# A change to a kernel

A Trainium2 kernel in raw Bass. Each change is traced through the code before it is run; then its result is given, and at the end why.

## The inputs

From the reference program:

~~~python
D_MODEL = 1024
BATCH = 1
SEQ = 512
DEPTH = 1
CHUNK = 64
POOL_WIDTH = 1024
POOL_WINDOWS = (2, 4, 8, 16)
POOL_GROUPS = len(POOL_WINDOWS)
POOL_GROUP_WIDTH = POOL_WIDTH // POOL_GROUPS
HGRN_WIDTH = 1024
HGRN_EXPAND = 128
HGRN_HEADS = HGRN_WIDTH // HGRN_EXPAND
HGRN_HEAD_V = HGRN_WIDTH // HGRN_HEADS
MIX_WIDTH = POOL_WIDTH + HGRN_WIDTH
IN_WIDTH = 2 * POOL_WIDTH + 4 * HGRN_WIDTH
EPS = 1e-6
GRID_W = 64
CTX_LEN = 256
D_MIX = D_MODEL
C_CONV = D_MIX // 2
CONV_K = 31
N_HEADS = 8
QK_NOPE = 64
QK_ROPE = 32
V_DIM = 64
Q_LORA = 384
KV_LORA = 256
D_FF = 2816
FFN_K = 3
Q_BLOCK = 128
ROPE_THETA = 10000.0
LN_EPS = 1e-5
ALPHA = (2 * DEPTH) ** 0.25
BETA = (8 * DEPTH) ** -0.25
D_IN = 2 * C_CONV + Q_LORA + KV_LORA + QK_ROPE
SOFTMAX_SCALE = (QK_NOPE + QK_ROPE) ** -0.5
_drawn_inputs = setup_inputs
def setup_inputs(seed=0):
    out = dict(first_inputs(seed))
    for name, value in second_inputs(seed + 1).items():
        if name != "x":
            out[name + "_2"] = value
    return out
def setup_inputs(seed=0):
    import zlib
    import numpy as np
    out = dict(_drawn_inputs(seed))
    spreads = {}
    factors = {'ada_b': 4.357,
     'pool_scale': 5.366,
     'hgrn_norm_w': 4.186,
     'norm_post_w': 3.524,
     'ctx_2': 7.958,
     'b_ada_2': 3.485,
     'conv_dw_b_2': 8.0,
     'conv_ln_g_2': 7.4,
     'conv_ln_b_2': 40.026,
     'q_norm_g_2': 8.0,
     'kv_norm_g_2': 8.0,
     'b_o_2': 5.389,
     'ln1_b_2': 2.683,
     'ffn_dw_b_2': 8.0,
     'b_down_2': 5.698,
     'ln2_b_2': 2.823}
    for name, (base, spread) in spreads.items():
        noise = np.random.default_rng([zlib.crc32(name.encode()), seed]).standard_normal(out[name].shape)
        drawn = base * np.exp(spread * noise) if base else spread * noise
        out[name] = __import__('jax').numpy.asarray(drawn.astype(out[name].dtype))
    for name, factor in factors.items():
        out[name] = (out[name] * factor).astype(out[name].dtype)
    return out
~~~

## The kernel

This version passes the check below. Parts that the changes do not touch are left out, as marked.

~~~python
import numpy as np
from contextlib import ExitStack
import concourse.bass as bass
from concourse import mybir
F32 = mybir.dt.float32
F32R = mybir.dt.float32r
U8 = mybir.dt.uint8
ALU = mybir.AluOpType
ACTF = mybir.ActivationFunctionType
AX = mybir.AxisListType
MUL, ADD, SUB = ALU.mult, ALU.add, ALU.subtract
S = 512
D = 1024
EPS1 = 1e-6
EPS2 = 1e-5
# ... lines 16 to 25 left out
def stream_layout():
# ... lines 27 to 59 left out
    def rows(name, *tiles):
        w(*[(name, 0, r0, 2, [(c, 512)]) for r0, c in tiles])
# ... lines 62 to 102 left out
        self.handle, self.n, self.at = handle, 0, {}
# ... lines 104 to 106 left out
    def then_inc(self, sem, *names, by=1):
        sem.n += by
        for name in names:
            if self.ins is None:
                assert name not in sem.at, name
                sem.at[name] = sem.n
            assert sem.at[name] == sem.n, name
        if self.ins is not None:
            self.ins.then_inc(sem.handle, by)
        return self
class Eng:
    def __init__(self, e):
        self.e, self.seen = e, {}
    def wait_ge(self, sem, name=None):
        if self.e is None:
            return
        if isinstance(sem, tuple):
            if name is not None:
                having = [z for z in sem if name in z.at]
                assert having, name
                for z in having:
                    self.wait_ge(z, name)
            return
        value = sem.n if name is None else sem.at[name]
        if self.seen.get(id(sem), 0) < value:
            self.e.wait_ge(sem.handle, value)
            self.seen[id(sem)] = value
    def put(self, fn):
        return Op(None if self.e is None else fn(self.e))
# ... lines 136 to 139 left out
    def mm(self, o, l, r, start, stop, skip=False):
        return self.put(lambda e: e.matmul(o, l, r, start=start, stop=stop, skip_group_check=skip))
# ... lines 142 to 147 left out
    def act(self, o, i, f, bias=0.0, scale=1.0, acc=None):
        if acc is not None:
            return self.put(lambda e: e.activation(o, i, f, bias=bias, scale=scale, accum_out=acc))
        if f == ACTF.Copy:
            return self.put(lambda e: e.activation(o, i, f))
        return self.put(lambda e: e.activation(o, i, f, bias=bias, scale=scale))
    def copy(self, o, i):
        return self.act(o, i, ACTF.Copy)
    def tt(self, o, a, b, op):
        return self.put(lambda e: e.tensor_tensor(o, a, b, op))
    def ts(self, o, a, s1, s2, o1, o2=None):
        if s2 is None:
            return self.put(lambda e: e.tensor_scalar(o, a, s1, None, o1))
        return self.put(lambda e: e.tensor_scalar(o, a, s1, s2, o1, o2))
    def stt(self, o, a, s, b, o1, o2):
        return self.put(lambda e: e.scalar_tensor_tensor(out=o, in0=a, scalar=s, in1=b, op0=o1, op1=o2))
    def dot(self, o, a, b, op, acc, scale=1.0, init=0.0):
# ... lines 165 to 168 left out
    def memset(self, o, v):
        return self.put(lambda e: e.memset(o, v))
# ... lines 171 to 184 left out
    def take(self, name, at=None):
# ... lines 186 to 191 left out
    def of(self, name):
        return self.bufs[self.no.get(name, 0)]
LAY = stream_layout()
OFFS, at_ = [], 0
BLOCKS = []
# ... lines 197 to 220 left out
B_POOL, B_OUT, B_IN2, B_O, B_UP, B_DOWN = 32, 54, 72, 100, 108, 152
# ... lines 222 to 241 left out
class Sems:
    def __init__(self, nc, ctx):
        def sem(name):
            return Sem(ctx.enter_context(nc.semaphore(name)))
        self.par, self.idn, self.msk, self.cs = sem("s_par"), sem("s_idn"), sem("s_msk"), sem("s_cs")
        self.c = sem("s_c")
        self.x = [sem(f"s_x{i}") for i in range(4)]
        self.ctx, self.crow, self.out = sem("s_ctx"), sem("s_crow"), sem("s_out")
        self.vec, self.row = sem("s_vec"), sem("s_row")
        self.raw = [sem(f"s_raw{i}") for i in range(NRAW)]
        self.early = [sem(f"s_early{i}") for i in range(NEARLY)]
        self.p_blk = sem("p_blk")
        self.p_sm = sem("p_sm")
        self.a_w, self.v_w = sem("a_w"), sem("v_w")
        self.a_ev, self.v_ev = sem("a_ev"), sem("v_ev")
        self.a_ax, self.v_ax = sem("a_ax"), sem("v_ax")
        self.a_h, self.v_h = sem("a_h"), sem("v_h")
        self.v_ada = sem("v_ada")
        self.a_s, self.v_s, self.g_s = sem("a_s"), sem("v_s"), sem("g_s")
# ... lines 261 to 267 stand in the diff
    for z in (sems.par, sems.idn, sems.msk, sems.cs, sems.c, sems.x, sems.ctx, sems.crow, sems.out, sems.vec, sems.row, sems.raw, sems.early, sems.p_blk, sems.p_sm,
              sems.a_w, sems.v_w, sems.a_ev, sems.v_ev, sems.a_ax, sems.v_ax, sems.a_h, sems.v_h, sems.v_ada,
              sems.a_s, sems.v_s, sems.g_s, sems.v_st, sems.a_st, sems.g_acc, sems.g_cv, sems.v_cv, sems.a_cv, sems.added):
        out += z if isinstance(z, list) else [z]
# ... lines 272 to 276 left out
def build_in(nc, ctx, A, out, consts, masks):
    def sb(name, shape, dt=F32, c=ctx):
        return c.enter_context(nc.sbuf_tensor(name, shape, dt))
    S_ = Sems(nc, ctx)
    EV, AX = (S_.a_ev, S_.v_ev), (S_.a_ax, S_.v_ax, S_.v_s, S_.v_h)
    IDN = sb("IDN", [128, 128])
    ONES = sb("ONES", [128, 128])
# ... lines 284 to 290 left out
    XL = sb("XL", [128, 8, S])
    DG = sb("DG", [128, 512])
    PTA = sb("PTA", [128, 1536])
# ... lines 294 to 298 left out
    main, aux = Banks(bank[0:4]), Banks(bank[4:8])
# ... lines 300 to 306 left out
    def newcols(n):
        a = px[0]
        px[0] += n
        assert px[0] <= 256
        return PX[:, a:a + n]
    M1, M2, MC = newcols(24), newcols(48), newcols(16)
# ... lines 313 to 319 stand in the diff
        return SCT[:, 16 * i:16 * i + 16]
    c1 = ExitStack()
# ... lines 322 to 351 left out
    XLT = XL[:, :, :].rearrange("p (i a) n -> p i (a n)", i=4)
# ... lines 353 to 368 left out
    OT = sb("OT", [128, S], F32, c2)
    DGR = [sb(f"DGR{i}", [128, S], F32R, c2) for i in range(2)]
    TMP = sb("TMP", [128, 1024], F32, c2)
# ... lines 372 to 376 left out
    VP = sb("VP", [128, 4, S + 30], F32, c2)
    CV = sb("CV", [128, 4, S], F32, c2)
# ... lines 379 to 381 left out
    CKV = sb("CKV", [128, 2, NKEY], F32, lat)
    KR = sb("KR", [128, NKEY], F32, lat)
# ... lines 384 to 390 stand in the diff
    VGF = VG[:, :, :].rearrange("p t n -> p (t n)")
    GOR, BOR = VGF[:, 0:D], VGF[:, D:2 * D]
    c2.close()
    acts.close()
# ... lines 395 to 400 stand in the diff
    YG = [PTA[:, 512 * i:512 * i + 512] for i in range(3)] + [sb("YG3", [128, S], F32, c3)[:, :]]
    c3.close()
# ... lines 403 to 436 left out
    def y_bank(i, h):
        return main.of(("y", i, h)) if ("y", i, h) in main.no else aux.of(("y", i, h))
    def oy_bank(i, h):
        return main.of(("oy", i, h)) if h == 0 else aux.of(("oy", i, h))
    def tr_bank(q):
        return (main.of(q), S_.a_ev) if q in main.no else (aux.of(q), S_.a_ax)
    def halves_of(l, *tiles):
# ... lines 444 to 465 stand in the diff
        for p, n in places + [("end", 93)]:
            for j, at in GLU_AT.items():
                if p == at and j != ADDED:
                    left[j] = 0
            plan[p] = []
            for _ in range(n):
                if left:
# ... lines 473 to 476 left out
                    if left[j] == 31:
                        del left[j]
# ... lines 479 to 484 stand in the diff
    def heads_at(nb, t):
        at = [(h, tick_of(nb, t) - 16 * h) for h in range(8) if -8 <= tick_of(nb, t) - 16 * h < 23]
        return [(h, s if h else HEAD0.get(s, s)) for h, s in at if h or HEAD0.get(s, s) is not None]
    def sp_prog(e):
        sp = Eng(e)
        def fetch(n):
            was = place(n)[1]
            if was is not None:
# ... lines 493 to 500 left out
            sp.dma(raw_of(n)[:, 0:size], src).then_inc(raw_sem(n), n, by=16)
        for i in range(2):
            sp.dma(XLT[:, 2 * i:2 * i + 2, :], xtok[:, 2 * i:2 * i + 2, :]).then_inc(S_.x[i], "x", by=16)
        item = {b: n for n, b in LAST_BLOCK.items()}
        to_x2, to_ctx = item[57] + 2, item[67]
        for n in range(len(LAY)):
            fetch(n)
            if n == to_x2:
                sp.wait_ge(S_.v_ax, ("dg", 7))
                sp.wait_ge(S_.v_h, ("mix", 3))
                for i in range(2):
                    sp.dma(XT2[:, 2 * i:2 * i + 2, :], xtok[:, 2 * i:2 * i + 2, :]).then_inc(S_.x[2 + i], "x2", by=16)
            if n == to_ctx:
                sp.wait_ge(S_.p_blk, B_OUT + 5)
                sp.wait_ge(S_.v_h, ("d", 0, 1))
                sp.dma(XC[:, :, :], csrc).then_inc(S_.ctx, "ctx", by=16)
        for i in range(4):
            for c in range(2):
                sp.wait_ge(S_.v_s, ("out", i, c))
                cs = slice(512 * c, 512 * c + 512)
                sp.dma(out[i * 128:(i + 1) * 128, cs], XLT[:, i, cs]).then_inc(S_.out, ("out", i, c), by=16)
        sp.wait_ge(S_.out, ("out", 3, 1))
    def pool_prog(e):
        g = Eng(e)
        def power(o, i, n, name):
            g.tt(o, i, NPOW[:, 0:n], ALU.pow).then_inc(S_.g_s, name)
        def clear(h):
            g.wait_ge(*((S_.p_sm, ("kv", h - 1)) if h else (S_.v_h, ("h", 3))))
            g.memset(AT[:, :], 0.0).then_inc(S_.g_s, ("at0", h))
        def total(h, l):
# ... lines 531 to 535 left out
            else:
                g.wait_ge(S_.g_s, ("tot", h, l - 1))
            if l == 8 and h > 1:
                g.wait_ge(S_.v_s, ("ss", h - 2))
            g.tt(totals(h, l), f[:, :, 0:1].rearrange("p n b -> p (n b)"), f[:, :, 1:2].rearrange("p n b -> p (n b)"), MUL)\
                .then_inc(S_.g_s, ("tot", h, l))
        def hgrn(h, step):
# ... lines 543 to 546 left out
            elif step == -6:
                for l in (5, 6, 7, 8):
                    total(h, l)
            elif step == -5:
                clear(h)
            elif step == 15:
                sc = sct(h % 2)
# ... lines 554 to 559 stand in the diff
        power(sct(0)[:, 4:8], sct(0)[:, 8:12], 4, "xd")
        for u in UP:
            g.memset(u[:, 0:16], 0.0).then_inc(S_.g_s)
        for step in range(-8, 0):
            hgrn(0, step)
        for nb in range(4, 32):
# ... lines 566 to 568 left out
        def pool_adds(p, m):
# ... lines 570 to 574 left out
            for i in range(p + 1):
                d, dst = 1 << i, UP[1 + i % 2]
                if i:
                    g.wait_ge(S_.g_s)
                op = g.tt(dst[:, 16:], src[:, 16:], src[:, 16 - d:528 - d], ADD)
                op.then_inc(S_.g_s, ("us", p, m) if i == p else ("us", p, m, i))
# ... lines 581 to 596 left out
        for c in range(2):
            cs = slice(2 * c, 2 * c + 2)
            g.wait_ge(S_.v_s, ("vy", c))
            power(RY[:, cs], VY[:, cs], 2, ("ry", c))
            g.wait_ge(S_.v_s, ("ex", c))
            power(RR[:, cs], EX[:, cs], 2, ("rr", c))
        g.wait_ge(S_.v_s, ("x1", 3))
        g.memset(VP[:, :, 0:15], 0.0)
        g.memset(VP[:, :, S + 15:S + 30], 0.0).then_inc(S_.g_s, "vp")
        g.wait_ge(S_.v_ax, "rk")
        power(RS[:, 8:14], RS[:, 0:6], 6, "prk")
        g.wait_ge(S_.v_ax, "rq")
        power(sct(0)[:, 4:8], sct(0)[:, 0:4], 4, "prq")
# ... lines 610 to 632 stand in the diff
                power(LR[:, lo_:hi], LV[:, lo_:hi], hi - lo_, (stage, "pow", lo_))
    def act_prog(e):
        a = Eng(e)
        def split(nb):
            if nb >= len(BLOCKS):
                return
            n, at, size = BLOCKS[nb]
            a.wait_ge(raw_sem(n), n)
            if nb >= NW:
                a.wait_ge(S_.p_blk, nb - NW)
            lo_ = 512 if nb < NW else 0
            a.copy(WH[nb % NW][:, lo_:size], raw_of(n)[:, at + lo_:at + size]).then_inc(S_.a_w, nb)
        def after(nb):
            split(nb + NW)
            a.wait_ge(S_.p_blk, nb)
        def hgrn(h, step):
            Vb, Kb, Bb, Qb, Gb = head_bufs(h)
            if step == -6:
                a.wait_ge(S_.p_sm, ("vt", h))
                a.copy(Vb, aux.of(("vt", h))).then_inc(S_.a_ax, ("vt", h))
# ... lines 653 to 828 left out
        for p, nb in ((2, 36), (1, 42), (0, 48)):
# ... lines 830 to 849 left out
        def h_tile(stage, k, c, bias, scale):
# ... lines 851 to 858 left out
            a.act(tscr(k, c), bk[:, 256 * (k % 2):256 * (k % 2) + 256], ACTF.Identity, bias=bias[:, k:k + 1],
                  scale=scale[:, k:k + 1]).then_inc(read, (stage, k, c), *[q] * (k % 2))
# ... lines 861 to 873 left out
        for nb in range(B_OUT, B_OUT + 14):
# ... lines 875 to 912 left out
        def ctx_tile(k):
# ... lines 914 to 920 left out
            a.act(tscr(k, 0), (main if k < 6 else aux).of(name)[:, 256 * (k % 2):256 * (k % 2) + 256], ACTF.Identity,
                  bias=MC[:, k:k + 1], scale=SC1C[:, k:k + 1])\
# ... lines 923 to 958 left out
        def glu(j, nb):
            a.wait_ge(S_.p_blk, nb + 1)
            a.wait_ge(S_.g_s, "vp")
            a.act(VP[:, j, 15:15 + S], main.of(("u2", j, 1)), ACTF.Sigmoid).then_inc(S_.a_ev, ("u2", j, 1))
        def tap_product(k):
            x, w = VP[:, ADDED, k:k + S], col("conv_dw_w_2", 4 * k + ADDED)
            if k == 0:
# ... lines 966 to 979 stand in the diff
        a.copy(CKV[:, 0, NCTX:NKEY], main.of(("kv", 0))).then_inc(S_.a_ev, ("kv", 0))
        a.wait_ge(S_.a_ev)
        a.wait_ge(S_.v_h, ("h2", 7, 1))
        a.act(PTA[:, 0:NKEY], CKV[:, 0, :], ACTF.Square).then_inc(S_.a_s, ("kvq", 0))
# ... lines 984 to 989 left out
        a.act(PTA[:, NKEY:2 * NKEY], CKV[:, 1, :], ACTF.Square).then_inc(S_.a_s, ("kvq", 1))
        split(80)
        def latent(m):
            split(77 + m + NW)
            a.wait_ge(S_.p_blk, 77 + m)
# ... lines 995 to 998 left out
            a.act(TMP[:, 512:1024] if m else TMP[:, 0:512], CQ[:, m, :], ACTF.Square).then_inc(S_.a_s, ("cqq", m))
# ... lines 1000 to 1010 left out
        for i in range(3):
            a.wait_ge(S_.p_blk, 76)
            a.copy(KH[i][64:128, :], KR[64:128, :]).then_inc(S_.a_h, ("kr", i))
        split(84)
        split(85)
        glu(1, 80)
# ... lines 1017 to 1034 stand in the diff
                if h > 2:
                    a.wait_ge(S_.p_sm, ("s", h - 3, 5))
                z = main.of(("k", h // 2, part))
# ... lines 1038 to 1044 left out
        def value_tiles(g, q):
            if q < 2:
                a.wait_ge(S_.p_sm, ("v", g, q))
            else:
                a.wait_ge(S_.p_blk, VALUE_BLOCK[g])
# ... lines 1050 to 1056 left out
        def maxima(h, j):
            c = 4 * (h % 2) + j
            a.wait_ge(S_.v_ax, ("mx", h, j))
            if h > 1:
                a.wait_ge(S_.p_sm, ("s", h - 2, 5))
            a.act(DGR[h % 2][:, js(j)], IDN[:, :], ACTF.Identity, scale=NM[:, c:c + 1]).then_inc(S_.a_s, ("dgr", h, j))
        def power_of(h, t):
            s = 6 * h + t
# ... lines 1065 to 1070 stand in the diff
            a.wait_ge(S_.v_s, ("rcp", h))
            if p > 1:
                a.wait_ge(S_.p_sm, ("ot", p - 2))
            for i in range(4):
                c = 65 * i + h % 2
                op = a.act(o[:, 128 * i + 64 * (h % 2):128 * i + 64 * (h % 2) + 64], z[:, c:c + 64], ACTF.Identity,
                           scale=RCP[:, 4 * (h % 2) + i:4 * (h % 2) + i + 1])
            op.then_inc(S_.a_ax, ("ov", h))
        def pair_high(p):
# ... lines 1080 to 1086 stand in the diff
        a.act(ONESR, IDN[:, :], ACTF.Identity, bias=1.0, scale=0.0).then_inc(S_.a_s, "onesr")
        split(91)
        key_high(0)
# ... lines 1090 to 1092 left out
        a.act(NM[:, 8:9], NPOW[:, 0:1], ACTF.Exp).then_inc(S_.a_s)
        maxima(0, 0)
        maxima(0, 1)
        split(92)
        value_tiles(0, 2)
        maxima(0, 2)
        maxima(0, 3)
        split(93)
# ... lines 1101 to 1119 stand in the diff
                    value_tiles(1, (h + t) - 5 if h == 1 else 2)
                if (h, t) == (2, 4):
                    split(VALUE_BLOCK[1] + NW)
# ... lines 1123 to 1144 stand in the diff
                .then_inc(S_.a_s, ("cs", j))
            a.wait_ge(S_.a_s)
            a.copy(MH[:, j, :], CV[:, j, :]).then_inc(S_.a_h, ("m", j))
        def r_square(stage, i, h):
            a.wait_ge(S_.v_st, (stage, "r", i, h))
            a.wait_ge(S_.a_st)
            x = TMP[:, 512:1024] if stage == "o" else YG[3]
            a.act(x, XLT[:, i, 512 * h:512 * h + 512], ACTF.Square, scale=2.0 ** -5, acc=LQ[:, 4 * h + i:4 * h + i + 1])\
                .then_inc(S_.a_st, (stage, "q", i, h))
        for nb in range(B_O + 1, B_O + 4):
# ... lines 1155 to 1162 left out
        h_tile("h3", 0, 0, B2, A2)
        h_tile("h3", 1, 0, B2, A2)
        r_square("o", 3, 1)
        for k in range(2, 8):
            h_tile("h3", k, 0, B2, A2)
        split(B_UP + 3)
        for k in range(8):
            h_tile("h3", k, 1, B2, A2)
        for i in range(3):
            split(B_UP + i + NW)
        for j in range(22):
            ys = [YG[(2 * j + m) % 4] for m in range(2)]
            for m in range(2):
# ... lines 1176 to 1183 left out
                a.act(ys[m], main.of(("up", j, m)), ACTF.Identity, bias=col("ffn_dw_b_2", 22 * m + j),
                      scale=tap(1, 22 * m + j)).then_inc(S_.a_s, ("up", j, m))
# ... lines 1186 to 1193 left out
        for nb in range(B_DOWN, len(BLOCKS) - NW):
# ... lines 1195 to 1205 left out
    def dve_prog(e):
        v = Eng(e)
        def split(nb):
            if nb >= len(BLOCKS):
                return
            n, at, size = BLOCKS[nb]
# ... lines 1212 to 1217 left out
        def dot(n, i, vec):
            _, name, j = LAY[n]
            w = raw_of(n)[:, D * i:D * i + D]
            dst, bias = (M1, "ada_b") if name == "ada_w" else (MC if vec == "cc" else M2, "b_ada_2")
# ... lines 1222 to 1232 left out
        def diag(dst, cols, n, name):
            for j in range(n):
                op = v.ts(dst[:, js(j)], IDN[:, :], cols[:, j:j + 1], None, MUL)
            op.then_inc(S_.v_s, ("diag", name))
# ... lines 1237 to 1294 left out
        def hgrn(h, step):
# ... lines 1296 to 1312 left out
            def sc(l):
                half, blk = (0, 128) if l == 0 else (1 << (l - 1), 1 << l)
                o = AT[:, :].rearrange("p (j n b) -> p j n b", n=128 // blk, b=blk)[:, :, :, half:blk]
                at = 256 * (1 - l % 2)
# ... lines 1317 to 1394 left out
        def pool_mix(p, m, nb):
# ... lines 1396 to 1399 left out
            bks, sem = (main, S_.v_ev) if p else (aux, S_.v_ax)
# ... lines 1401 to 1412 left out
        for nb in range(32, 36):
# ... lines 1414 to 1417 left out
        for p, nb in ((2, 36), (1, 42), (0, 48)):
# ... lines 1419 to 1450 left out
        for nb in range(B_OUT, B_OUT + 14):
# ... lines 1452 to 1493 left out
        def before_second(c):
            cs = slice(2 * c, 2 * c + 2)
            vy, mg, me, md, mx, ry, mm, ex, sq, bx = (z[:, cs] for z in (VY, MG, ME, MD, MX, RY, MM, EX, SQ2, BX))
# ... lines 1497 to 1659 left out
        def maxima(h, j):
            c = 4 * (h % 2) + j
            v.wait_ge(S_.p_sm, ("mx", h, j))
            if h > 1:
                v.wait_ge(S_.a_s, ("dgr", h - 2, j))
            v.maxneg(NM[:, c:c + 1], PB[2 + (j % 2 if h == 0 else 0)][:, 0:NKEY]).then_inc(S_.v_ax, ("mx", h, j), ("mx2", h, j))
# ... lines 1666 to 1672 left out
        def pair_low(p):
            v.wait_ge(S_.a_h, ("m", 4 + p))
            v.tt(ML[:, 4 + p, :], aux.of(("ot", p)), MH[:, 4 + p, :].bitcast(F32), SUB).then_inc(S_.v_h, ("m", 4 + p), ("ot", p))
# ... lines 1676 to 1681 left out
        maxima(0, 0)
        maxima(0, 1)
        split(92)
        maxima(0, 2)
        maxima(0, 3)
        query(1)
        split(93)
        query_low(1)
        for h in range(8):
# ... lines 1691 to 1706 stand in the diff
                    query_low(h + 2)
                if t == 5 and h in (2, 4, 6):
                    pair_low(h // 2 - 1)
# ... lines 1710 to 1746 stand in the diff
            v.wait_ge(S_.v_st)
            v.tt(x, z, gate[:, hs], MUL).then_inc(done, (stage + "y", i, h))
            v.wait_ge(done, (stage + "y", i, h))
            v.dot(XLT[:, i, hs], XLT[:, i, hs], x, ADD, LS[:, 4 * h + i:4 * h + i + 1])\
                .then_inc(S_.v_st, (stage, "r", i, h))
        def ln_cols(stage, lo_, hi):
# ... lines 1753 to 1757 left out
            v.ts(m, m, 1.0 / D, None, MUL).then_inc(S_.v_s)
# ... lines 1759 to 1761 left out
            v.stt(var, LQ[:, cs], EPS2, LQ[:, cs2], ADD, ADD).then_inc(S_.v_s, (stage, "m", lo_))
            v.wait_ge(S_.v_s)
            v.tt(var, var, q, SUB).then_inc(S_.v_s, (stage, "v", lo_))
        def ln_apply(lo_, hi):
            cs = slice(lo_, hi)
            v.wait_ge(S_.g_s, ("o", "pow", lo_))
            v.stt(LT2[:, cs], LM[:, cs], -1.0, LR[:, cs], MUL, MUL).then_inc(S_.v_s)
            v.wait_ge(S_.v_s)
            for i in range(lo_, hi):
                v.ts(XLT[:, i, :], XLT[:, i, :], LR[:, i:i + 1], LT2[:, i:i + 1], MUL, ADD).then_inc(S_.v_s, ("x2", i))
        v.wait_ge(S_.row, "o")
        for i in range(4):
            v.stt(XLT[:, i, :], XLT[:, i, :], ALPHA, BOR, MUL, ADD).then_inc(S_.v_st)
# ... lines 1775 to 1778 left out
        for nb in range(B_O + 1, B_O + 4):
            split(nb + NW)
        def o_residual(i, h):
            tile_done("oy", i, h, B_O + 3, B_O + 7)
# ... lines 1783 to 1806 left out
        for j in range(22):
            ys = [YG[(2 * j + m) % 4] for m in range(2)]
# ... lines 1809 to 1862 left out
        for nb in range(B_DOWN, len(BLOCKS) - NW):
# ... lines 1864 to 1886 left out
    def pe_prog(e):
        pe = Eng(e)
        def take(name, at=None):
# ... lines 1890 to 1893 left out
        def take_aux(name, at=None):
            bk = aux.take(name, at)
            if aux.before(name) is not None:
                pe.wait_ge(AX, aux.before(name))
            return bk
        def sums(bk, src, n, c, first=None, last=True, skip=False):
            for j in range(n):
                op = pe.mm(bk[:, c + j:c + j + 1], src[:, js(j)], ONES[:, 0:1],
                           True if first is None else first and j == 0, last, skip)
            return op
        def spread(name, src, n, ready, bk=None):
            bk = take_aux(name) if bk is None else bk
            pe.wait_ge(S_.v_s, ("diag", ready))
            pe.mm(bk[:, 0:128 * n], ONES[:, :], src[:, 0:128 * n], True, True).then_inc(S_.p_sm, name)
        def tiles(bk, nb, xh, xl, ks, nk, tick=None, first=True, last=True, ready=None, sem=None, w=128, part=None,
                  order=None):
# ... lines 1910 to 1930 left out
        def x_tiles(*ks):
            bks = [take_aux(("xh", k), k % 4) for k in ks]
# ... lines 1933 to 2080 left out
        for p, nb in ((2, 36), (1, 42), (0, 48)):
# ... lines 2082 to 2087 left out
        def rows(bks, nb, xs, first, last, which=range(4), done=True):
            wh, wl = WH[nb % NW], WL[nb % NW]
            pe.wait_ge(S_.v_w, nb)
            for q, (xh, xl, ready) in enumerate(xs):
                cs = slice(512 * q, 512 * q + 512)
                pe.wait_ge(*ready)
                for i in which:
                    op = pe.mm3(bks[i], xh[:, js(i)], xl[:, js(i)], wh[:, cs], wl[:, cs], first and q == 0, last and q == 1)
# ... lines 2096 to 2109 stand in the diff
            return [(*mix_at(kk % 16), (S_.v_h, ("mix", kk % 16))) for kk in (k, k + 1)]
        def turned(name, *cols):
            for n, z in enumerate(cols):
                op = pe.tr(aux.of(name)[0:8, js(n)], z, IDN[:, :])
            op.then_inc(S_.p_sm, name)
        ys = [take(("y", i, 0)) for i in range(3)] + [take_aux(("y", 3, 0))]
        at = aux.no[("y", 3, 0)]
        for n, k in enumerate((4, 6, 8, 2, 10, 12, 14, 0)):
# ... lines 2118 to 2125 left out
        ys = [take(("y", 0, 1))] + [take_aux(("y", i, 1), (at + 4 - i) % 4) for i in (1, 2, 3)]
# ... lines 2127 to 2138 left out
        def turn_tiles(stage, c, src, ready, banks):
            for q, at in banks.items():
                name = stage + "t", q, c
                bk = take(name) if at is None else take_aux(name, at)
                for k in (2 * q, 2 * q + 1):
                    for n in range(2):
                        i = 2 * c + n
                        pe.wait_ge(S_.v_s, (ready, i))
                        op = pe.tr(bk[:, 256 * (k % 2) + 128 * n:256 * (k % 2) + 128 * n + 128], src[:, i, js(k)], IDN[:, :])
                op.then_inc(S_.p_sm, (stage + "t", q, c))
        def halves(first, names, stage, turn):
            bks = [take(name) for name in names]
# ... lines 2151 to 2169 left out
        bk = take("kvc")
# ... lines 2171 to 2201 left out
        for nb in range(82, 86):
            tiles(take(("u2", (nb - 78) // 2, nb % 2)), nb, hh, hl, (), 8)
        def query(h, at=None):
            tiles(take(("q", h), at), QUERY_BLOCK[h], lambda k: CH[:, k, :], lambda k: CL[:, k, :], (), 3,
                  ready=lambda k: ("cq", k))
        def keys(p, at=(None, None)):
# ... lines 2208 to 2211 left out
        def value_tiles(g, q, at=None):
# ... lines 2213 to 2225 left out
        def maxima(h, j):
            b = 2 * (j % 2) if h == 0 else 0
            z = [take_aux(("mx", h, j), b), take_aux(("mx2", h, j), b + 1)]
            pe.wait_ge(S_.a_h, ("q", h))
            pe.wait_ge(S_.a_h, ("k", h))
            pe.wait_ge(S_.a_h, ("kr", 2))
            pe.mm(z[0], QH[h % 3][:, js(j)], KH[h % 3][:, 0:512], True, True)
            pe.mm(z[1][:, 0:256], QH[h % 3][:, js(j)], KH[h % 3][:, 512:NKEY], True, True).then_inc(S_.p_sm, ("mx", h, j))
# ... lines 2234 to 2259 left out
        def turned_pair(p):
            bk = take_aux(("ot", p), 3 if p < 3 else 2)
            pe.wait_ge(S_.a_ax, ("ov", 2 * p + 1))
            for i in range(4):
                op = pe.tr(bk[:, js(i)], OTS[p % 2][:, js(i)], IDN[:, :])
            op.then_inc(S_.p_sm, ("ot", p))
# ... lines 2266 to 2272 left out
        maxima(0, 2)
        query(1)
        maxima(0, 3)
        n = 0
        for h in range(8):
            for t in range(6):
                scores(h, t)
                if t == 3:
                    if h in (2, 4, 6):
                        turned_pair(h // 2 - 1)
# ... lines 2283 to 2293 stand in the diff
                if t == 5 and h % 2 == 0 and h < 6:
                    keys(h // 2 + 1, (2 + n % 2, 3 - n % 2))
# ... lines 2296 to 2329 stand in the diff
            tiles(take(("up", i // 2, i % 2)), B_UP + i, hh, hl, (), 8)
        def ffn(k):
            return [(AH[:, j, :], AL[:, j, :], (S_.v_h, ("f", j))) for j in (k, k + 1)]
        ys = [take_aux(("fy", i, 0), i) for i in range(4)]
        for n in range(11):
            rows(ys, B_DOWN + n, ffn(2 * n), n == 0, n == 10)
        ys = [take(("fy", i, 1)) for i in range(4)]
        half = [ys[3], None]
        def last_rows(nb, xs, c, first, last):
            wh, wl = WH[nb % NW], WL[nb % NW]
            for q, (xh, xl, ready) in enumerate(xs):
# ... lines 2341 to 2344 left out
        for n in range(7):
            nb, xs = B_DOWN + 11 + n, ffn(2 * n)
# ... lines 2347 to 2350 left out
            last_rows(nb, xs, 1, n == 0, False).then_inc(S_.p_blk, nb)
# ... lines 2352 to 2364 left out
    for sem in S_.every:
        sem.n = 0
# ... lines 2367 to 2407 left out
def host_layout(np, inputs):
# ... lines 2409 to 2413 left out
    for it in stream_layout():
# ... lines 2415 to 2418 left out
        blocks = it[1]
        views = []
        for name, at, r0, nk, sets in blocks:
            a = np.asarray(inputs[name])
            a = a[at[0]][at[1]] if isinstance(at, tuple) else a[at]
            rows = a[r0 * 128:(r0 + nk) * 128]
            if r0 + nk > a.shape[0] // 128:
                rows = np.concatenate([rows, a[:(r0 + nk) * 128 - a.shape[0]]], axis=0)
# ... lines 2427 to 2429 left out
    return {
        "params": np.concatenate(cols, axis=1),
        "rows": np.concatenate([np.tile(np.asarray(inputs[n]).reshape(1, D), (128, 1))
# ... lines 2433 to 2454 left out
~~~

## The check

Each version is built for the chip and then run in the instruction-level simulator with its race detector on. The run must end, and the outputs must be finite and agree with the reference within bounds. A version can fail by a data race, a semaphore race, a deadlock, NaN or inf, wrong values, a read of memory that it has not written, or a refusal by the build. The simulator fills memory that was never written with NaN and refuses most reads of bytes that still belong to an earlier tile.

## Change 1, to the kernel above

~~~diff
--- before.py
+++ after.py
@@ -261,7 +261,7 @@
         self.v_st, self.a_st = sem("v_st"), sem("a_st")
         self.g_acc = sem("g_acc")
         self.g_cv, self.v_cv, self.a_cv = sem("g_cv"), sem("v_cv"), sem("a_cv")
-        self.added = sem("s_added")
+        self.added = [sem(f"s_added{i}") for i in range(2)]
         self.every = [z for z in vars_of(self)]
 def vars_of(sems):
     out = []
@@ -313,7 +313,7 @@
     LB, LT, OML, BX = newcols(8), newcols(8), newcols(8), newcols(4)
     A1, G1, BG, BD, LC = newcols(8), newcols(8), newcols(8), newcols(8), newcols(32)
     SC1, SC2, SC1C, A2, B2 = newcols(8), newcols(8), newcols(8), newcols(8), newcols(8)
-    CST, CNT, NM = newcols(8), newcols(16), newcols(12)
+    CST, EPSC, NM = newcols(8), newcols(1), newcols(12)
     LAST = MC[:, 0:8]
     RS = SCT[:, 16:32]
     def sct(i):
@@ -384,7 +384,7 @@
     lat.close()
     VG = sb("VG", [128, 6, 768], F32, c2)
     CKH, CKL = (z[:, 3:6, :].rearrange("p a n -> p (a n)").rearrange("p (k n) -> p k n", n=NKEY) for z in (CH, CL))
-    PR = [z[:, 512 * i:512 * i + 512] for z, n in ((PTA, 3), (TMP, 2)) for i in range(n)]
+    PR = [PTA[:, 512 * i:512 * i + 512] for i in range(3)]
     RCP = SCT[:, 48:56]
     VGs = VG[:, :, :].rearrange("p t (a s n) -> p t a s n", a=4, s=3)
     csrc = A["ctx"].rearrange("(i p) d -> p i d", p=128)
@@ -395,6 +395,7 @@
     ROWS5 = sb("ROWS5", [128, 8 * D])
     ROWS = {name: ROWS5[:, n * D:n * D + D] for n, name in enumerate(("g2", "bd", "ln1_g_2", "ln2_g_2", "ln2_b_2"))}
     OTS = [OT[:, :], ROWS5[:, 4096 + 3 * 512:4096 + 4 * 512]]
+    PR += [ROWS5[:, 7 * 512:8 * 512], ROWS5[:, 15 * 512:16 * 512]]
     c3 = ExitStack()
     AH = sb("AH", [128, 22, S], F32R, c3)
     AL = sb("AL", [128, 22, S], F32R, c3)
@@ -444,22 +445,21 @@
         return [z.rearrange("p (n b) -> p n b", b=1 << l) for z in tiles]
     def tap(i, b):
         return col("ffn_dw_w_2", 44 * i + b)
-    CONV_AT = {"75a": 2, "75b": 3, "76": 3, "78": 2, "79": 2, "81": 2, "82": 2, "83": 5, "84": 5, "85": 6, "86": 4}
+    CONV_AT = {"75a": 2, "75b": 4, "76": 3, "78": 3, "79": 3, "81": 2, "82": 2, "83": 6, "84": 6, "85": 6, "86": 4}
     GLU_AT = {1: "82", 2: "84", 3: "86"}
     def conv_step(h, t):
-        return (2, 1, 2, 2, 2, 1)[t] if h == 7 else (0, 0, 5, 0, 0, 2)[t] if h % 2 == 0 else (0, 0, 3, 0, 0, 1)[t]
+        if h > 5:
+            return ((0, 1, 2, 2, 1, 2), (2, 1, 2, 2, 1, 2))[h - 6][t]
+        return ((0, 1, 1, 1, 0, 3), (0, 0, 1, 1, 0, 2))[h % 2][t]
     ADDED = 1
-    def added_at(h, t):
+    def product_at(h, t):
+        at = {0: 0, 2: 1, 3: 2}.get(t)
         if h == 7:
-            return 27 + t if t < 4 else None
-        return 6 + 3 * h + t // 2 if t % 2 == 0 else None
-    def added_to(k):
-        return (DG[:, :], OT[:, :])[k % 2] if k < 6 else (ROWS5[:, 3584:4096], ROWS5[:, 7680:8192], DG[:, :])[k % 3]
-    def convolved(eng, j):
-        if j == ADDED:
-            eng.wait_ge(S_.added, ("tap", 30))
-        else:
-            eng.wait_ge(S_.v_cv, ("cv", j))
+            return 29 + t if t < 2 else None
+        return None if at is None else 8 + 3 * h + at
+    LANES = [CV[:, ADDED, :], TMP[:, 512:1024]]
+    def product_of(k):
+        return LANES[k] if k < 2 else (DG[:, :], TMP[:, 0:512])[k % 2]
     def conv_plan():
         plan, ends, left, last = {}, {ADDED: "end"}, {0: 0}, None
         places = [(p, n) for p, n in CONV_AT.items()] + [((h, t), conv_step(h, t)) for h in range(8) for t in range(6)]
@@ -479,6 +479,10 @@
                         ends[j] = p
         return plan, ends
     CONV, CONV_END = conv_plan()
+    def square_at(j):
+        p = CONV_END[j]
+        at = 48 if p == "end" or j == 3 else 2 if isinstance(p, str) else 6 * p[0] + p[1] + 2
+        return at if at < 44 else None
     def tick_of(nb, t):
         return 4 * (nb - 4) + t if nb < B_POOL else 112 + 4 * POOL_TICKS.index(nb) + t
     HEAD0 = {5: None, 6: None, 8: 5, 9: 6, 10: None, 11: 9, 12: 10}
@@ -554,6 +558,7 @@
                 g.wait_ge(S_.v_s, ("st", h))
                 power(sc[:, 4:8], sc[:, 0:4], 4, ("pow", h))
         g.memset(ONES[:, :], 1.0).then_inc(S_.g_s, "ones")
+        g.memset(EPSC, EPS2)
         g.memset(NPOW[:, :], -0.5).then_inc(S_.g_s, "npow")
         g.wait_ge(S_.g_s, "npow")
         g.wait_ge(S_.v_s, "xv")
@@ -610,23 +615,22 @@
         g.wait_ge(S_.v_h, ("cq", 2))
         g.wait_ge(S_.v_h, ("kr", 2))
         g.memset(VGs[:, :, :, 1, :], 1.0).then_inc(S_.g_s, "vone")
-        for k in range(1, 31):
+        for k in range(2, 31):
             g.wait_ge(S_.a_cv, ("prod", k))
-            if k == 1:
-                g.wait_ge(S_.a_cv, ("prod", 0))
-            else:
-                g.wait_ge(S_.added, ("tap", k - 1))
-            x = added_to(k)
-            g.put(lambda e: e.dma_start(CV[:, ADDED, :], x, accum_op=ADD)).then_inc(S_.added, ("tap", k), by=16)
+            if k > 3:
+                g.wait_ge(S_.added[k % 2], ("tap", k - 2))
+            lane, x = LANES[k % 2], product_of(k)
+            g.put(lambda e: e.dma_start(lane, x, accum_op=ADD)).then_inc(S_.added[k % 2], ("tap", k), by=16)
         g.wait_ge(S_.p_sm, ("s", 7, 0))
-        for j in (1, 2):
-            convolved(g, j)
-            g.tt(DG[:, :], DG[:, :] if j > 1 else CV[:, 0, :], CV[:, j, :], ADD).then_inc(S_.g_cv, ("n1", j))
+        for k in (29, 30):
+            g.wait_ge(S_.added[k % 2], ("tap", k))
+        for j in (2, 1):
+            g.wait_ge(S_.v_cv, ("cv", 0))
+            g.wait_ge(S_.v_cv, ("cv", j))
+            g.tt(DG[:, :], DG[:, :] if j < 2 else CV[:, 0, :], CV[:, j, :], ADD).then_inc(S_.g_cv, ("n1", j))
             g.wait_ge(S_.a_cv, ("sq", j))
             g.tt(VP[:, 0, 0:512], VP[:, 0, 0:512], VP[:, j, 0:512], ADD).then_inc(S_.g_cv, ("n2", j))
             g.wait_ge(S_.g_cv)
-        g.wait_ge(S_.v_s, "nv")
-        power(CNT[:, 8:12], CNT[:, 4:8], 4, "npw")
         for stage, groups in (("o", ((0, 2), (2, 4))), ("f", ((0, 1), (1, 2), (2, 3), (3, 4)))):
             for lo_, hi in groups:
                 g.wait_ge(S_.v_s, (stage, "v", lo_))
@@ -966,14 +970,12 @@
                 a.wait_ge(S_.v_ev, ("u2", ADDED, 0))
                 a.act(CV[:, ADDED, :], x, ACTF.Identity, bias=col("conv_dw_b_2", ADDED), scale=w).then_inc(S_.a_cv, ("prod", k))
                 return
-            if k < 3:
-                a.wait_ge(S_.p_sm, "rqd" if k == 2 else ("rkd", 1))
-            elif k in (6, 7, 8):
-                a.wait_ge(S_.p_blk, 85)
-                a.wait_ge(S_.added, ("tap", 5))
+            if k < 4:
+                a.wait_ge(S_.p_sm, "rqd")
+                a.wait_ge(S_.p_sm, "rq")
             else:
-                a.wait_ge(S_.added, ("tap", k - 2 if k < 6 else k - 3))
-            a.act(added_to(k), x, ACTF.Identity, scale=w).then_inc(S_.a_cv, ("prod", k))
+                a.wait_ge(S_.added[k % 2], ("tap", k - 2))
+            a.act(product_of(k), x, ACTF.Identity, scale=w).then_inc(S_.a_cv, ("prod", k))
         a.dma(CS[:, :], consts[:, 704:704 + NKEY]).then_inc(S_.cs, "cs", by=16)
         split(76)
         a.wait_ge(S_.p_blk, 74)
@@ -1017,18 +1019,18 @@
         for m in range(3):
             a.wait_ge(S_.v_s, ("cqn", 0))
             a.copy(CH[:, m, :], CQ[:, m, :]).then_inc(S_.a_h, ("cq", m))
-        tap_product(0)
-        tap_product(1)
+        for k in range(4):
+            tap_product(k)
         split(86)
         split(87)
-        tap_product(2)
+        tap_product(4)
         glu(2, 82)
-        tap_product(3)
+        tap_product(5)
         split(88)
+        tap_product(6)
         split(89)
-        tap_product(4)
         glu(3, 84)
-        tap_product(5)
+        tap_product(7)
         def key_high(h):
             for part, (lo, hi) in enumerate(((NCTX, NKEY), (0, NCTX))):
                 a.wait_ge(S_.p_blk, KEY_BLOCK[h // 2])
@@ -1065,6 +1067,8 @@
             a.wait_ge(S_.p_sm, ("s", h, t))
             if s > 4:
                 a.wait_ge(S_.p_sm, ("o", (s - 5) // 6, (s - 5) % 6 // 3))
+            else:
+                a.wait_ge(S_.p_blk, 85)
             a.act(PR[s % 5], main.of(("s", h, t)), ACTF.Exp, scale=SCALE).then_inc(S_.a_ev, ("s", h, t))
         def values_out(h):
             o, z, p = OTS[h // 2 % 2], aux.of(("ov", h)), h // 2
@@ -1080,7 +1084,7 @@
             a.wait_ge(S_.p_sm, ("ot", p))
             a.copy(MH[:, 4 + p, :], aux.of(("ot", p))).then_inc(S_.a_h, ("m", 4 + p))
         def conv_square(j):
-            convolved(a, j)
+            a.wait_ge(S_.v_cv, ("cv", j))
             a.act(VP[:, j, 0:512], CV[:, j, :], ACTF.Square).then_inc(S_.a_cv, ("sq", j))
         after(86)
         query_high(0)
@@ -1101,19 +1105,23 @@
         query_high(1)
         for h in range(8):
             for t in range(6):
+                if t in (3, 4) and h < 7:
+                    maxima(h + 1, t - 1)
                 power_of(h, t)
+                if t in (1, 2) and h < 7:
+                    maxima(h + 1, t - 1)
+                if product_at(h, t):
+                    tap_product(product_at(h, t))
                 if t == 0 and h % 2 and h < 6:
                     key_high(h + 2)
-                if t == 1 and h:
+                if t == 0 and h:
                     values_out(h - 1)
-                if t < 4 and h < 7:
-                    maxima(h + 1, t)
-                if t == 4 and h in (2, 4, 6):
-                    pair_high(h // 2 - 1)
-                if t == 1 and h % 2 and h < 6:
+                if t == 2 and h % 2 and h < 6:
                     split(KEY_BLOCK[(h + 1) // 2] + NW)
                 if t == 3 and h < 6:
                     split(QUERY_BLOCK[h + 2] + NW)
+                if t == 4 and h in (2, 4, 6):
+                    pair_high(h // 2 - 1)
                 if t == 4 and h < 6:
                     query_high(h + 2)
                 if (h, t) in ((1, 4), (1, 5), (2, 4)):
@@ -1123,22 +1131,25 @@
                 if t == 5 and h % 2 == 0 and h < 6:
                     key_high(h + 2)
                 for j in range(4):
-                    if CONV_END[j] != "end" and 6 * CONV_END[j][0] + CONV_END[j][1] + 2 == 6 * h + t < 44:
+                    if square_at(j) == 6 * h + t:
                         conv_square(j)
-                if added_at(h, t):
-                    tap_product(added_at(h, t))
         values_out(7)
         a.wait_ge(S_.p_sm, ("o", 7, 1))
         a.wait_ge(S_.vec, "g2")
         for n, row in enumerate((GOR, BOR)):
             a.dma(row, VEC[1 + n:2 + n, :].partition_broadcast(128)).then_inc(S_.row, *["o"] * n, by=16)
         def last_squares():
-            for j in range(4):
-                if CONV_END[j] == "end" or 6 * CONV_END[j][0] + CONV_END[j][1] + 2 >= 44:
+            for j in range(3):
+                if square_at(j) is None:
                     conv_square(j)
             split(B_O + NW)
         last_squares()
         pair_high(3)
+        conv_square(3)
+        a.wait_ge(S_.v_ax, "cvq")
+        a.act(VP[:, 2, 0:512], VP[:, 2, 0:512], ACTF.Ln, bias=EPSC).then_inc(S_.a_s)
+        a.wait_ge(S_.a_s)
+        a.act(VP[:, 2, 0:512], VP[:, 2, 0:512], ACTF.Exp, scale=-0.5).then_inc(S_.a_s, "crs")
         for j in range(4):
             a.wait_ge(S_.v_cv, ("cn", j))
             a.act(CV[:, j, :], CV[:, j, :], ACTF.Silu, bias=col("conv_ln_b_2", j), scale=col("conv_ln_g_2", j))\
@@ -1691,16 +1702,18 @@
             for t in range(6):
                 if t == 0 and h % 2 and h < 6:
                     key_low(h + 1)
-                if t < 4 and h < 7:
-                    maxima(h + 1, t)
                 if t == 0 and h:
                     divisors(h - 1)
                 if t == 1 and h % 2 and h < 6:
                     key_low(h + 2)
+                if t in (0, 2, 3) and h < 7:
+                    maxima(h + 1, (0, 0, 1, 2)[t])
                 if t == 2 and h % 2 and h < 6:
                     split(KEY_BLOCK[(h + 1) // 2] + NW)
                 if t == 3 and h < 6:
                     query(h + 2)
+                if t == 4 and h < 7:
+                    maxima(h + 1, 3)
                 if t == 4 and h < 6:
                     split(QUERY_BLOCK[h + 2] + NW)
                 if t == 5 and h < 6:
@@ -1710,37 +1723,32 @@
                 if t == 5 and h == 2:
                     split(VALUE_BLOCK[1] + NW)
                 conv((h, t))
-        cm, cv_, cr, cq_ = (CNT[:, 4 * i:4 * i + 4] for i in range(4))
+        cm, cv_ = VP[:, 1, 0:512], VP[:, 2, 0:512]
         divisors(7)
+        for k in (29, 30):
+            v.wait_ge(S_.added[k % 2], ("tap", k))
+        v.tt(LANES[0], LANES[0], LANES[1], ADD).then_inc(S_.v_cv, ("cv", ADDED))
         conv("end")
         split(B_O + NW)
-        st = aux.of("cvs")
+        pair_low(3)
         v.wait_ge(S_.p_sm, "cvs")
-        v.ts(cm, st[:, 0:4], 1.0 / 512, None, MUL)
-        v.ts(cv_, st[:, 4:8], 1.0 / 512, EPS2, MUL, ADD).then_inc(S_.v_ax, "cvs")
+        v.ts(cm, aux.of("cvs"), 1.0 / 512, None, MUL).then_inc(S_.v_ax, "cvs")
         v.wait_ge(S_.v_ax, "cvs")
-        v.tt(cq_, cm, cm, MUL).then_inc(S_.v_s)
-        v.wait_ge(S_.v_s)
-        v.tt(cv_, cv_, cq_, SUB).then_inc(S_.v_s, "nv")
-        pair_low(3)
-        v.wait_ge(S_.g_s, "npw")
-        v.stt(cq_, cm, -1.0, cr, MUL, MUL).then_inc(S_.v_s)
-        diag(VP[:, 2, 0:512], cr, 4, "cvd1")
-        v.wait_ge(S_.v_s)
-        diag(VP[:, 3, 0:512], cq_, 4, "cvd2")
+        v.tt(cv_, cm, cm, MUL).then_inc(S_.v_s, "cmm")
+        v.wait_ge(S_.p_sm, "cvq")
+        v.wait_ge(S_.v_s, "cmm")
+        v.stt(cv_, aux.of("cvq"), 1.0 / 512, cv_, MUL, SUB).then_inc(S_.v_ax, "cvq")
         for j in range(4):
-            v.wait_ge(S_.p_sm, "cvd1")
-            v.tt(CV[:, j, :], CV[:, j, :], aux.of("cvd1"), MUL).then_inc(S_.v_cv)
-            v.wait_ge(S_.p_sm, "cvd2")
-            v.wait_ge(S_.v_cv)
-            v.tt(CV[:, j, :], CV[:, j, :], aux.of("cvd2"), ADD).then_inc(S_.v_cv, ("cn", j))
+            v.tt(CV[:, j, :], CV[:, j, :], cm, SUB).then_inc(S_.v_cv, ("cc", j))
+        v.wait_ge(S_.a_s, "crs")
+        for j in range(4):
+            v.wait_ge(S_.v_cv, ("cc", j))
+            v.tt(CV[:, j, :], CV[:, j, :], cv_, MUL).then_inc(S_.v_cv, ("cn", j))
             if j:
                 lo(ML[:, j - 1, :], CV[:, j - 1, :], MH[:, j - 1, :], ("m", j - 1), ("m", j - 1))
         v.wait_ge(S_.v_cv)
         v.wait_ge(S_.a_h, ("m", 3))
         v.tt(ML[:, 3, :], CV[:, 3, :], MH[:, 3, :].bitcast(F32), SUB).then_inc(S_.v_h, ("m", 3))
-        v.wait_ge(S_.p_sm, "cvd2")
-        v.ts(CNT[:, 0:1], CNT[:, 0:1], 1.0, None, MUL).then_inc(S_.v_ax, "cvd1", "cvd2")
         def residual(stage, i, h, z, gate, x):
             hs = slice(512 * h, 512 * h + 512)
             done = S_.v_ax if h == (stage == "o") else S_.v_ev
@@ -2096,14 +2104,12 @@
             if done:
                 op.then_inc(S_.p_blk, nb)
             return op
-        def by_token(bks, blocks, name, alone=False, turn=None, early=()):
+        def by_token(bks, blocks, name, turn=None):
             for i in range(4):
-                for n, (nb, xs) in enumerate(blocks):
-                    if turn and i == 3 and n == 3:
+                for nb, xs in blocks:
+                    if turn and i == 3 and nb == blocks[-1][0]:
                         turn()
-                    if n == 0 and i in early:
-                        continue
-                    op = rows(bks, nb, xs, alone and n == 0, n == 3, (i,), i == (2 if early and n == 0 else 3))
+                    op = rows(bks, nb, xs, False, nb == blocks[-1][0], (i,), i == 3)
                 if i < 3:
                     op.then_inc(S_.p_sm, (name, i))
         def mixes(k):
@@ -2283,11 +2289,15 @@
                     values(h, 0)
                 elif t == 0 and h:
                     values(h - 1, 1)
-                if t < 4 and h < 7:
+                if t in (0, 3) and h < 7:
                     maxima(h + 1, t)
+                if t == (2 if h < 6 else 1) and h < 7:
+                    maxima(h + 1, 1)
                 if t == 2 and h < 6:
                     query(h + 2, 2 + n % 2)
                     n += 1
+                if t == 2 and h < 7:
+                    maxima(h + 1, 2)
                 if (h, t) in ((1, 3), (1, 4), (2, 3)):
                     value_tiles(1, t - 3 if h == 1 else 2, 2 + n % 2)
                     n += 1
@@ -2296,34 +2306,34 @@
         values(7, 1)
         def conv_sums():
             bk = take_aux("cvs", 0)
-            pe.wait_ge(S_.g_cv, ("n2", 2))
-            sums(bk, DG, 4, 0, True, False, True)
-            sums(bk, VP[:, 0, 0:512], 4, 4, False, False, True)
+            pe.wait_ge(S_.g_cv, ("n2", 1))
+            pe.mm(bk, ONES[:, :], DG[:, :], True, False)
+            bk2 = take_aux("cvq", 2)
+            pe.mm(bk2, ONES[:, :], VP[:, 0, 0:512], True, False)
             pe.wait_ge(S_.a_cv, ("sq", 3))
-            sums(bk, CV[:, 3, :], 4, 0, False, True, True)
-            sums(bk, VP[:, 3, 0:512], 4, 4, False, True, True).then_inc(S_.p_sm, "cvs")
+            pe.mm(bk, ONES[:, :], CV[:, 3, :], False, True).then_inc(S_.p_sm, "cvs")
+            pe.mm(bk2, ONES[:, :], VP[:, 3, 0:512], False, True).then_inc(S_.p_sm, "cvq")
         def merged(k):
             return [(MH[:, j, :], ML[:, j, :], (S_.v_h, ("m", j))) for j in (k, k + 1)]
         ys = [take(("oy", i, 0), i) for i in range(4)]
         ys2 = {}
-        for n, k in enumerate((4, 6, 0, 2)):
-            if n == 1:
-                rows(ys, B_O + n, merged(k), False, False, (0, 1), False)
-                spread("cvd1", VP[:, 2, :], 4, "cvd1", take_aux("cvd1", 0))
-                spread("cvd2", VP[:, 3, :], 4, "cvd2", take_aux("cvd2", 2))
-            if n == 0:
-                rows(ys, B_O + n, merged(k), True, False, (0, 1), False)
-                turned_pair(3)
-            rows(ys, B_O + n, merged(k), n == 0, n == 3, (2, 3) if n < 2 else range(4))
-            if n == 0:
-                conv_sums()
-                for i in (3, 1):
-                    ys2[i] = take_aux(("oy", i, 1), i)
-                    rows(ys2, B_O + 4, merged(4), True, False, (i,), False)
+        def second_half(i):
+            ys2[i] = take_aux(("oy", i, 1), i)
+            return rows(ys2, B_O + 4, merged(4), True, False, (i,), False)
+        rows(ys, B_O, merged(4), True, False, (0, 1), False)
+        turned_pair(3)
+        rows(ys, B_O, merged(4), True, False, (2, 3))
+        conv_sums()
+        for i in (3, 1):
+            second_half(i)
+        rows(ys, B_O + 1, merged(6), False, False)
         for i in (0, 2):
-            ys2[i] = take_aux(("oy", i, 1), i)
-        by_token(ys2, [(B_O + 4 + n, merged(k)) for n, k in enumerate((4, 6, 0, 2))], "oy", True,
-                 lambda: turn_tiles("h3", 0, XLT, "x2", {0: 0, 1: 1, 2: 2, 3: None}), (1, 3))
+            op = second_half(i)
+        op.then_inc(S_.p_blk, B_O + 4)
+        rows(ys, B_O + 2, merged(0), False, False)
+        rows(ys, B_O + 3, merged(2), False, True)
+        by_token(ys2, [(B_O + 5 + n, merged(k)) for n, k in enumerate((6, 0, 2))], "oy",
+                 lambda: turn_tiles("h3", 0, XLT, "x2", {0: 0, 1: 1, 2: 2, 3: None}))
         halves(B_UP, [("up", 0, 0), ("up", 0, 1), ("up", 1, 0)], "h3",
                lambda: turn_tiles("h3", 1, XLT, "x2", {0: 3, 1: 1, 2: 2, 3: 0}))
         for i in range(3, 44):
~~~

### Trace

1. The diff in order.
- `added` becomes two semaphores. `CNT` (16 columns) gives way to `EPSC` (1).
- `PR[3]` and `PR[4]` move from TMP to ROWS5[3584:4096] and ROWS5[7680:8192].
- `CONV_AT` and `conv_step` get new counts. `product_at`, `LANES`, `product_of` and `square_at` are new.
- Pool: memset of EPSC, taps 2..30 on two lanes, sums over j = 2 then 1, `npw` power removed.
- ACT: new product waits, exp wait on block 85, reordered head loop, Ln/Exp for the norm.
- DVE: `maxima` moved, lanes merged, norm rewritten on 512-wide rows.
- PE: `maxima` moved, `cvs` and `cvq` in aux banks 0 and 2, output projection reordered.

2. Is the list handled where semaphores are collected? `out += z if isinstance(z, list) else [z]` accepts it, and every printed wait indexes `S_.added[k % 2]`. The 15 columns saved in PX cannot trip `px[0] <= 256`.

3. Lanes by hand.
- k=0 writes CV[:,1] and k=1 writes TMP[512:1024].
- k=2 writes DG, and its DMA adds DG into lane 0. k=3 writes TMP[0:512], added into lane 1.
- The DMA for k=2 waits for `("prod", 2)`, which follows prod 0 on ACT's in-order queue.
- k=4 on ACT waits for tap 2 before overwriting DG. On Pool `k > 3` waits for tap 2 before adding to lane 0 again.
- k=30 uses DG and lane 0; k=29 uses TMP[0:512] and lane 1.
The Trainium skill's DMA page warns that two DMAs in flight on one semaphore mix their increments, and that an accumulate leaves its destination unguarded. Here each semaphore and each lane has at most one DMA in flight, since k waits for k-2. That closes both.

4. Are all products made? 0..3, 4, 5, 6, 7 come before the loop. Then h=0 gives 8, 9, 10 at t=0, 2, 3; h=6 gives 26, 27, 28; h=7 gives 29, 30 at t=0, 1. That makes 31, in order. Product 4 waits for tap 2, for which Pool needs `("cq", 2)` and `("kr", 2)`; ACT has already issued its cq and kr copies. No cycle shows.

5. Who else holds TMP when products 1 and 3 are written? The squares `("cqq", m)` fill both halves. ACT waits for p_sm `"rqd"` and `"rq"`. The increment of p_sm `"rq"` is in lines left out; Pool's wait on v_ax `"rq"` fits a bank of that name. During attention TMP formerly held PR[3] and PR[4], so the repeated query code cannot use it as scratch.

6. New PR slots. These bytes served products 6, 7 and 8 before, behind `p_blk` 85. For s <= 4 the new `else` waits for block 85; from s=5 the wait is on `("o", ...)`. s=43 is the last use of PR[3] and s=44 of PR[4]; both are read by values(7,1). ROWS5[3584:4096] lies inside the `ln2_g_2` row, whose load is left out. OTS[1] starts at 5632, clear of both slots.

7. Could the reordered head loop lock up?
- PE at h<6, t=2 issues scores(h,2), maxima(h+1,1), query(h+2), maxima(h+1,2). The last needs DVE to free banks 0 and 1 by maxima(h+1,1), at DVE t=2.
- PE maxima 3 is at t=3, while DVE reads 2 at t=3 and 3 at t=4.
- ACT takes 2 before power(h,3) and 3 before power(h,4). Neither PE step needs those later exps.
- For h=6, maxima(7,1) moves to t=1 and DVE still reads it at t=2.
- `values_out(h-1)` at t=0 needs divisors(h-1), which needs o(h-1,1), issued on PE after scores(h,0). Its exps belong to the previous head.
- DGR reuse waits for s(h-2,5), and NM reuse for `("dgr", h-2, j)`, with h that of `maxima` itself.
No cycle.

8. Convolution count. `CONV_AT` totals 41, heads 0..5 give 3·6+3·4=30, h=6 gives 8 and h=7 gives 10: 89 of 93, leaving 4 for `"end"`. By "83" there are 29 taps, so j=0 may end at a string place. `square_at` maps a string to tick 2, and ACT then waits for `("cv", 0)`. j=3 maps to None and has its own call.

9. Final sums. DVE waits for taps 29 and 30, then writes CV[:,1] with `("cv", ADDED)`. Pool waits for both taps before overwriting DG, then for cv 0, cv j and sq j. Does sq 2 cover sq 0? ACT issues 0 no later than 2, in ascending j on a tie and in `last_squares`. Pool's second pass waits for `g_cv`, so the in-place DG add is ordered.

10. PE sums. `ones.T @ src` puts the channel sum of each token on all partitions, 512 columns, one bank. The two open groups lie in aux 0 and aux 2, so neither start clears the other's bits, as the Trainium skill's PSUM page requires. Bank 2 held `("ot", 3)`. `take_aux` waits for v_h from pair_low(3), which waits for ACT pair_high(3). DVE has pair_low(3) before its `cvs` wait, and ACT has pair_high(3) before conv_square(3), so there is no cycle.

11. Norm. `cm` overwrites VP[:,1] and `cv_` VP[:,2] after p_sm `cvs`, itself after `("n2", 1)`, Pool's last read of VP[:,1], which follows `("n2", 2)`, its last read of VP[:,2]. `stt` gives q/512 − mean², with one PSUM input. ACT computes Ln(v+EPS2), waits, then Exp(−0.5·), which is rsqrt. Who writes EPSC? A Pool memset without an increment, just before the `npow` memset on the same queue. Pool's queue is strict FIFO, but that page warns that its cores are not a barrier to one another. Each core's partitions are its own, and npow's completion needs every core, each past its EPSC share. ACT's own wait for g_s `"vp"` in `glu`, on a later Pool memset, carries that to ACT. `("cc", j)` and `crs` order the later multiplications.

12. Projection. ys starts with B_O and ends with B_O+3. ys2 starts with B_O+4 for i = 3, 1, 0, 2 and ends at B_O+7. Banks 0 and 2 are released by v_ax `cvs` and `cvq`. `p_blk` for B_O+4 now precedes B_O+2, but waits go by recorded name. The B_O+4 split needs block B_O, finished before conv_sums, and all four token tiles precede the B_O+4 increment. The removed `spread` calls take their own waits with them.

13. Nothing printed fails. The riskiest access is exp into ROWS5 and the products into TMP; `a.wait_ge(S_.p_blk, 85)` and the `rq`/`rqd` waits close them as far as shown. What remains is the unseen `ln2_g_2` load and unseen early TMP readers. The forecast is a pass.

Verdict before the run: it passes the check (chance of passing: 77 in 100).

### Result

The version passed the check. It also gave the right result on a Trainium2 chip.

## Why change 1 passed

A near version deadlocked:

~~~text
DeadlockException: Deadlock detected!
simulate(): machine quiescent with 61 timeline(s) still parked — deadlock:
  core 0 I-10405: parked on SemWait { wait: SyncWait { sync_type: semaphore, id: 122, ant_name: Some("p_sm"), wait_mode: sem_ge_imm, wait_value: Some(220), wait_reg: None }, receive_overhead_ns: 7 }
  core 0 I-1969: parked on SemWait { wait: SyncWait { sync_type: semaphore, id: 128, ant_name: Some("v_ax"), wait_mode: sem_ge_imm, wait_value: Some(102), wait_reg: None }, receive_overhead_ns: 8 }
[cut]
~~~

From that version to this one:

~~~diff
--- before.py
+++ after.py
@@ -482,5 +482,5 @@
     def square_at(j):
         p = CONV_END[j]
-        at = 48 if p == "end" else 2 if isinstance(p, str) else 6 * p[0] + p[1] + 2
+        at = 48 if p == "end" or j == 3 else 2 if isinstance(p, str) else 6 * p[0] + p[1] + 2
         return at if at < 44 else None
     def tick_of(nb, t):
@@ -1140,5 +1140,5 @@
             a.dma(row, VEC[1 + n:2 + n, :].partition_broadcast(128)).then_inc(S_.row, *["o"] * n, by=16)
         def last_squares():
-            for j in range(4):
+            for j in range(3):
                 if square_at(j) is None:
                     conv_square(j)
@@ -1146,4 +1146,5 @@
         last_squares()
         pair_high(3)
+        conv_square(3)
         a.wait_ge(S_.v_ax, "cvq")
         a.act(VP[:, 2, 0:512], VP[:, 2, 0:512], ACTF.Ln, bias=EPSC).then_inc(S_.a_s)
@@ -1730,7 +1731,7 @@
         conv("end")
         split(B_O + NW)
+        pair_low(3)
         v.wait_ge(S_.p_sm, "cvs")
         v.ts(cm, aux.of("cvs"), 1.0 / 512, None, MUL).then_inc(S_.v_ax, "cvs")
-        pair_low(3)
         v.wait_ge(S_.v_ax, "cvs")
         v.tt(cv_, cm, cm, MUL).then_inc(S_.v_s, "cmm")
~~~

The easiest break is bank reuse in `conv_sums`. `turned_pair(3)` uses `take_aux(("ot", p), 3 if p < 3 else 2)`, so aux bank 2 holds `("ot", 3)`. `take_aux("cvq", 2)` must wait until `pair_low(3)` on DVE has read that bank and incremented `v_h` for `("ot", p)`. Yet the matmul that increments `p_sm` as "cvs" stands after `take_aux("cvq", 2)` on PE's queue.

The passing version calls `pair_low(3)` before `v.wait_ge(S_.p_sm, "cvs")`, so the bank is released first. Its own inputs come earlier: `turned_pair(3)` on PE, then `pair_high(3)` on ACT. The near version had the wait first. DVE then waited for "cvs", and PE waited for the release from `pair_low(3)`, queued behind that DVE wait. The rule comes from the code: in-order queues with a wait cycle.

The message shows instructions parked on `p_sm` 220 and `v_ax` 102. They are likely the "cvs" wait and a wait for DVE work behind it, such as ACT's "cvq"; the message names neither. The ACT move of `conv_square(3)` does not bear on the cycle, because `conv("end")` precedes both DVE orders.

The trace in hindsight. The forecast was right. Step 10 decided it: it named bank 2's holder, the release by `pair_low(3)`, and "DVE has pair_low(3) before its `cvs` wait".

Step 8 is false in "By "83" there are 29 taps": 2+4+3+3+3+2+2+6 gives 25, and j=0 reaches 31 at "85". Step 6 is false in "both are read by values(7,1)": s=43 and s=44 are h=7, t=1 and 2, which are in group 0, `values(7, 0)`. Step 6 is also false in "These bytes served products 6, 7 and 8 before": the old `added_to` took `k % 3`, so product 8 went to `DG`, and only 6 and 7 of these three went to the ROWS5 slots. Step 11 credits "that page", the PSUM page of step 10, with the warning that Pool's cores are not a barrier to one another; the Trainium skill's GPSIMD page gives it.

Steps 5 and 6 rested on left-out lines for `"rq"`, early TMP readers and the `ln2_g_2` load; the passing run found no fault there. Step 4 covered only ACT's copies, while Pool waits on DVE's `v_h`; that wait too was met.

To carry over. When a matmul group takes a second PSUM bank before its first group's semaphore increment, check that the reader releasing that bank does not queue behind a wait for that increment.
